# A change to a kernel

A Trainium2 kernel in raw Bass. Each change is traced through the code before it is run; then its result is given, and at the end why.

## The inputs

From the reference program:

~~~python
D_MODEL = 1024
BATCH = 1
SEQ = 1024
DEPTH = 1
N_MEM = 256
EPS = 1e-6
POOL_WINDOWS = (2, 4, 8, 16)
N_POOL_GROUPS = len(POOL_WINDOWS)
POOL_WIDTH = D_MODEL // 2
POOL_GC = POOL_WIDTH // N_POOL_GROUPS
FOX_HEADS = 8
FOX_DH = 64
FOX_WIDTH = FOX_HEADS * FOX_DH
Q_BLOCK = 128
GATE_WIDTH = 2 * D_MODEL
IN_SPLITS = (POOL_WIDTH, POOL_WIDTH + FOX_WIDTH, POOL_WIDTH + 2 * FOX_WIDTH,
             POOL_WIDTH + 3 * FOX_WIDTH, POOL_WIDTH + 3 * FOX_WIDTH + FOX_HEADS)
IN_COLS = POOL_WIDTH + 3 * FOX_WIDTH + FOX_HEADS + GATE_WIDTH
X_HEADS = 4
X_DH = 128
X_WIDTH = X_HEADS * X_DH
D_FF = ((8 * D_MODEL // 3 + 255) // 256) * 256
kernel_name = "hybrid_pool_fox_gated_block"
_drawn_inputs = setup_inputs
def setup_inputs(seed: int = 0) -> dict:
    key = jax.random.key(seed)
    ks = jax.random.split(key, 24)
    f32 = jnp.float32
    def nrm(k, shape, fan_in):
        return jax.random.normal(k, shape, f32) * (fan_in ** -0.5)
    def gain(k, shape):
        return 1.0 + 0.05 * jax.random.normal(k, shape, f32)
    L = DEPTH
    return {
        "x": jax.random.normal(ks[0], (BATCH, SEQ, D_MODEL), f32),
        "mem": jax.random.normal(ks[1], (BATCH, N_MEM, D_MODEL), f32),
        "norm_mix_g": gain(ks[2], (L, D_MODEL)),
        "w_in": nrm(ks[3], (L, D_MODEL, IN_COLS), D_MODEL),
        "b_forget": 3.0 + 0.5 * jax.random.normal(ks[4], (L, FOX_HEADS), f32),
        "b_gate": 0.02 * jax.random.normal(ks[5], (L, GATE_WIDTH), f32),
        "pool_w": nrm(ks[6], (L, N_POOL_GROUPS, POOL_GC, POOL_GC), POOL_GC),
        "pool_scale": gain(ks[7], (L, POOL_WIDTH)),
        "w_pool_out": nrm(ks[8], (L, POOL_WIDTH, D_MODEL), POOL_WIDTH),
        "w_fox_out": nrm(ks[9], (L, FOX_WIDTH, D_MODEL), FOX_WIDTH),
        "w_out": nrm(ks[10], (L, D_MODEL, D_MODEL), D_MODEL),
        "norm_x_g": gain(ks[11], (L, D_MODEL)),
        "norm_mem_g": gain(ks[12], (L, D_MODEL)),
        "w_xq": nrm(ks[13], (L, D_MODEL, X_WIDTH), D_MODEL),
        "w_xkv": nrm(ks[14], (L, D_MODEL, 2 * X_WIDTH), D_MODEL),
        "w_xo": nrm(ks[15], (L, X_WIDTH, D_MODEL), X_WIDTH),
        "norm_ffn_g": gain(ks[16], (L, D_MODEL)),
        "w_ffn_in": nrm(ks[17], (L, D_MODEL, 2 * D_FF), D_MODEL),
        "w_ffn_out": nrm(ks[18], (L, D_FF, D_MODEL), D_FF),
        "norm_final_g": gain(ks[19], (D_MODEL,)),
    }
def setup_inputs(seed=0):
    import zlib
    import numpy as np
    out = dict(_drawn_inputs(seed))
    spreads = {}
    factors = {'b_gate': 8.0, 'norm_x_g': 8.0, 'norm_mem_g': 7.502, 'norm_ffn_g': 8.0}
    for name, (base, spread) in spreads.items():
        noise = np.random.default_rng([zlib.crc32(name.encode()), seed]).standard_normal(out[name].shape)
        drawn = base * np.exp(spread * noise) if base else spread * noise
        out[name] = __import__('jax').numpy.asarray(drawn.astype(out[name].dtype))
    for name, factor in factors.items():
        out[name] = (out[name] * factor).astype(out[name].dtype)
    return out
~~~

## The kernel

This version passes the check below. Parts that the changes do not touch are left out, as marked.

~~~python
from contextlib import ExitStack
import concourse.bass as bass
from concourse import mybir
FP32 = mybir.dt.float32
F32R = mybir.dt.float32r
BF16 = mybir.dt.bfloat16
ALU = mybir.AluOpType
ACT = mybir.ActivationFunctionType
AX = mybir.AxisListType.X
P = 128
S = 1024
D = 1024
T = S // P
KD = D // P
HALF = 512
# ... lines 16 to 20 left out
HEADS, DH = 8, 64
PAIRS = HEADS // 2
# ... lines 23 to 40 left out
C_FO = C_PO + 4
C_WO = C_FO + 4
C_XK = C_WO + 14
C_XV = C_XK + 4
C_XQ = C_XV + 4
C_XO = C_XQ + 4
C_FF = C_XO + 4
N_CHUNKS = C_FF
XT_MEM, XT_CROSS = 0, 2
XO_ORDER = [(t, n) for half in range(2) for n in range(2) for t in range(4 * half, 4 * half + 4)]
XO_ADDED = {tn: 4 * T + i + 1 for i, tn in enumerate(XO_ORDER)}
XO_OUT = {tn: 21 + i + 1 for i, tn in enumerate(XO_ORDER)}
N_X, N_MEM, N_CROSS, N_FFN, N_OUT = 0, T, T + 2, 2 * T + 2, 3 * T + 2
OPS = ("B11", "B21", "B22", "T3", "T1", "T2", "T4")
# ... lines 55 to 70 stand in the diff
    if n >= C_XK:
        return n - 8
    return n - 6 if wo_product(n) == P3 else n
def raw_last(n):
    if C_XK <= n < C_XK + RAWS:
        return n - 4
    return n - 8 if wo_product(n) == P3 else n - RAWS
PAIRS_F = 2 * NJ
ORDER = ([(0, P1), (0, P2), (1, P1), (1, P2)] + [(0, q) for q in range(2, 7)] + [(1, q) for q in range(2, 7)]
# ... lines 80 to 137 left out
for part in range(8 * T):
# ... lines 139 to 179 left out
def build(nc, x, mem, norm_mix_g, w_in, b_forget, b_gate, pool_w, pool_scale, w_pool_out,
          w_fox_out, w_out, norm_x_g, norm_mem_g, w_xq, w_xkv, w_xo, norm_ffn_g, w_ffn_in,
          w_ffn_out, norm_final_g, out):
    x2, mem2, out2 = x[0], mem[0], out[0]
# ... lines 184 to 194 left out
    with ctx:
        def keep(name, shape, dt=FP32):
            return ctx.enter_context(nc.sbuf_tensor(name, shape, dt))
        def place(name, kb, shape, dt=FP32):
            with ExitStack() as st:
                if kb:
                    st.enter_context(nc.sbuf_tensor(f"under_{name}", [P, int(kb * 256)], FP32))
                return st.enter_context(nc.sbuf_tensor(name, shape, dt))
# ... lines 203 to 259 left out
        za = [place(f"za{m}", kb, [P, S]) for m, kb in enumerate((40, 44, 48, 52, 56, 60, 32, 180))]
# ... lines 261 to 263 left out
        negc = [place(f"negc{i}", kb, [P, S]) for i, kb in enumerate((112, 116, 108))]
        prob = [place(f"prob{i}", 120 + 8 * i, [P, 2, S]) for i in range(2)]
        prob_t = place("prob_t", 136, [P, 2, S])
        o_sb = place("o_sb", 144, [P, PAIRS, S])
        gf = [place(f"gf{m}", 4 * m, [P, S]) for m in range(KD)]
        o_kb = (160, 168, 80, 64)
        o_hi = [place(f"o_hi{p}", kb, [P, S], F32R) for p, kb in enumerate(o_kb)]
# ... lines 271 to 278 stand in the diff
        xn_m = place("xn_m", 160, [P, 2, D])
        mt_hi = place("mt_hi", 40, [P, KD, MEM], F32R)
        mt_lo = place("mt_lo", 48, [P, KD, MEM], F32R)
        xk_hi = place("xk_hi", 0, [P, XH, MEM], F32R)
# ... lines 283 to 333 left out
        hi_ready, lo_ready, w_used = sem("hi_ready"), sem("lo_ready"), sem("w_used")
# ... lines 335 to 338 left out
        xn_ready, xt_done, xt_hi, xt_lo = sem("xn_ready"), sem("xt_done"), sem("xt_hi"), sem("xt_lo")
# ... lines 340 to 342 left out
        f_step, negc_stored, t3_ready = sem("f_step"), sem("negc_stored"), sem("t3_ready")
# ... lines 344 to 346 left out
        d_in, mix_done, mix_hi, mix_lo = [sem(f"d_in{i}") for i in range(2)], sem("mix_done"), sem("mix_hi"), sem("mix_lo")
        g_in = [sem(f"g_in{i}") for i in range(2)]
        po_done, za_done, gf_in, gate_ready = sem("po_done"), sem("za_done"), [sem(f"gf_in{i}") for i in range(2)], sem("gate_ready")
        y_done, y_gated, z_sum, z_hi_ready, z_lo_ready = (sem("y_done"), sem("y_gated"), sem("z_sum"), sem("z_hi_ready"),
                                                          sem("z_lo_ready"))
        qk_in = [sem(f"qk_in{i}") for i in range(2)]
        qk_hi, qk_lo, q2_zeroed, negc_loaded = sem("qk_hi"), sem("qk_lo"), sem("q2_zeroed"), [sem(f"negc_loaded{i}") for i in range(3)]
        sc_done, sc_biased, exp_ready, inv_ready, prob_ready = (
            sem("sc_done"), sem("sc_biased"), sem("exp_ready"), sem("inv_ready"), sem("prob_ready"))
# ... lines 356 to 361 left out
        xr_loaded, bank_out, xr_added, out_ready, out_stored = (sem("xr_loaded"), sem("bank_out"), sem("xr_added"),
# ... lines 363 to 370 left out
        t_sum, unit_done, unit_hi, unit_lo = sem("t_sum"), sem("unit_done"), sem("unit_hi"), sem("unit_lo")
# ... lines 372 to 376 left out
        quad_in = {"B11": top_in, "B12": top_in, "B22": [sem(f"quad_in_B22{i}") for i in range(len(GROUPS))]}
# ... lines 378 to 405 left out
        def raw_of_chunk(n):
            q = wo_product(n)
            if q in WO_SUMS:
                return wo_sums[WO_SUMS[q]][:, 2 * HALF * (n % 2):2 * HALF * (n % 2 + 1)]
            return w_raw[n % RAWS][:]
        def z_tile(q, k):
            if q == "S1":
                return gf[4 + k][:, HALF:]
            if q == "S3":
# ... lines 415 to 421 stand in the diff
        wo_in = {"B12": (g_in[0], 144), "B22": (g_in[1], 144), "B11": (gf_in[0], 80), "B21": (gf_in[1], 80)}
        wo_summed, wo_summed_0 = def_ev, 4
        block = ctx.enter_context(nc.Block())
        def half_of(h):
            return slice(h * HALF, (h + 1) * HALF)
        def tile_of(t):
            return slice(t * P, (t + 1) * P)
        slot_hi = [w_hi[(C_XO + 1 + i // 2) % SLOTS][:, half_of(i % 2)] for i in range(6)] + [t[:, :] for t in late_hi]
# ... lines 430 to 434 left out
        def front_operand(g, q):
            if g in (2, 3) and q in (P1, P2):
                return e_raw[g - 2][0 if q == P1 else 1][:, :, :]
# ... lines 438 to 473 left out
        def token_sum(b, i):
            return (tok_3[:, b % 2, :], tok_t[:, b % 2, :], tok_t[:, 2, :], tok_t[:, 3, :])[i]
# ... lines 476 to 480 left out
        def _(sp):
            def load_raw(n):
                if n >= RAWS:
                    sp.wait_ge(lo_ready, raw_last(n) + 1)
                else:
                    sp.wait_ge(op_lo, N_FRONT)
                    sp.wait_ge(s_sum, 4 * NF)
                sp.dma_start(w_raw[n % RAWS][:], chunk_view(n)).then_inc(raw_loaded[n % RAWS], 16)
# ... lines 489 to 569 left out
            def load_gate(v):
# ... lines 571 to 573 left out
                sp.dma_start(g_st[:, v % 2, :], gate_dram[c][:, half_of(h)]).then_inc(g_in[v % 2], 16)
# ... lines 575 to 578 left out
            for u in range(PAIRS * T + 1):
# ... lines 580 to 582 left out
                if u == 2:
# ... lines 584 to 586 left out
                    for g in range(NG):
                        sp.dma_start(d_in_sb[:, g, :], d_dram[g]).then_inc(d_in[g // 2], 16)
                    sp.dma_start(pw_sb[:], pool_w.rearrange("g c d -> c g d")).then_inc(d_in[0], 16)
# ... lines 590 to 599 left out
                for part in (2 * u, 2 * u + 1):
                    if part in GATED_IN and GATED_IN[part] < 14:
                        load_gate(GATED_IN[part] + 2)
                if u == PAIRS * T:
                    sp.wait_ge(w_used, C_FO)
                    for i in range(4):
                        sp.wait_ge(c_stored[i], 16 * FST[i, LAST_PAIR])
                    for m in range(KD):
                        sp.dma_start(gf[m][:], gate_dram[KD + m]).then_inc(gf_in[m // 4], 16)
                if u in SPLIT_AT:
                    load_raw(SPLIT_AT[u] + 2)
# ... lines 611 to 628 stand in the diff
                if g >= 2:
                    sp.wait_ge(op_lo, N_FRONT + NTH[g - 2, P4] + 1)
                    sp.wait_ge(s_sum, 4 * NF + 4 * (g - 2) + 4)
                elif g == 1:
                    sp.wait_ge(lo_ready, C_FF)
                else:
                    sp.wait_ge(xn_ready, N_FFN)
# ... lines 636 to 649 left out
            def load_quad(q, i):
                two_, col = {"B11": (0, 0), "B12": (0, 1), "B21": (1, 0), "B22": (1, 1)}[q]
                sp.wait_ge(prod_done, N_FRONT + N_PROD - {"B11": 5, "B22": 4, "B12": 1, "B21": 0}[q])
# ... lines 653 to 674 left out
            for i in range(T - 2):
                sp.wait_ge(out_ready, i + 1)
                sp.dma_start(out2[tile_of(LAST[i]), :], y_out[i % 4][:]).then_inc(out_stored[i % 4], 16)
            sp.wait_ge(ss_ready, N_OUT + T + 4 + 1)
            sp.dma_start(out2[tile_of(LAST[T - 2]), :], y_last[0][:]).then_inc(out_stored[2], 16)
            for h in range(2):
                sp.wait_ge(out_ready, T - 1 + h)
                sp.dma_start(out2[tile_of(LAST[T - 1]), half_of(h)], y_last[1][:, half_of(h)]).then_inc(out_stored[3], 16)
# ... lines 683 to 685 left out
        def _(pool):
# ... lines 687 to 702 left out
            def split_lo(n):
                pool.wait_ge(hi_ready, n + 1)
                if n:
                    pool.wait_ge(lo_ready, n)
                nc.gpsimd.tensor_tensor(w_lo[n % SLOTS][:], w_raw[n % RAWS][:], w_hi[n % SLOTS][:].bitcast(FP32), ALU.subtract).then_inc(lo_ready, 1)
# ... lines 708 to 729 left out
            for t in range(4):
                pool.wait_ge(xn_ready, 4 + t + 1)
                nc.gpsimd.tensor_tensor(tok_f[:, t, :], x_t[4 + t][:, 0:HALF], x_t[t][:, 0:HALF], ALU.subtract).then_inc(t_sum, 1)
            nc.gpsimd.memset(f_w[:, :, HEADS:F_ROWS].bitcast(FP32), 0.0).then_inc(consts_set, 1)
            def token_less(t):
                pool.wait_ge(t_sum, t + 1)
                pool.wait_ge(unit_done, 8)
                if t == 3:
                    pool.wait_ge(xn_half, 5)
                nc.gpsimd.tensor_tensor(x_t[4 + t][:, 0:HALF], x_t[4 + t][:, HALF:], x_t[4 + t][:, 0:HALF],
                                        ALU.subtract).then_inc(t3_ready, 1)
# ... lines 741 to 744 left out
            for t in range(4):
                pool.wait_ge(unit_done, 12 + t + 1)
                nc.gpsimd.tensor_tensor(tok_f[:, t, :], x_t[4 + t][:, HALF:], tok_f[:, t, :], ALU.subtract).then_inc(t_sum, 1)
# ... lines 748 to 751 left out
            for t in range(4):
                pool.wait_ge(unit_done, 18 + t + 1)
                nc.gpsimd.tensor_tensor(tok_f[:, t, :], tok_f[:, t, :], x_t[t][:, HALF:], ALU.subtract).then_inc(t_sum, 1)
# ... lines 755 to 765 left out
            pool.wait_ge(op_lo, NTH1[LAST_PAIR - 1, P4] + 1)
# ... lines 767 to 777 left out
            split_lo(0)
            load_negc(3)
            load_negc(4)
            for n in (1, 2):
                split_lo(n)
            load_negc(5)
            load_negc(6)
            split_lo(3)
            load_negc(7)
# ... lines 787 to 819 stand in the diff
            load_gain(norm_x_g)
            for s in range(8):
                if s in POOL_SPLITS:
                    split_lo(C_XK + s + 2)
# ... lines 824 to 827 left out
            def w_sums(g):
                for half in range(2):
                    pool.wait_ge(pair_in[g % 2][half], 8 * NF + 16 * (g // 2 + 2))
                if g:
                    pool.wait_ge(op_lo, N_FRONT + NTH[g - 1, P6] + 1)
# ... lines 833 to 835 left out
                nc.gpsimd.tensor_tensor(s3, a11, a21, ALU.subtract).then_inc(s_sum, 1)
                pool.wait_ge(s_sum, 4 * NF + 4 * g + 1)
                nc.gpsimd.tensor_tensor(s2, a22, s3, ALU.subtract).then_inc(s_sum, 1)
                pool.wait_ge(s_sum, 4 * NF + 4 * g + 2)
                nc.gpsimd.tensor_tensor(s4, a12, s2, ALU.subtract).then_inc(s_sum, 1)
                nc.gpsimd.tensor_tensor(s1, s2, a11, ALU.add).then_inc(s_sum, 1)
            def hidden_sums(j):
# ... lines 843 to 847 left out
                nc.gpsimd.tensor_tensor(s3, a11, a21, ALU.subtract).then_inc(h_summed, 1)
                pool.wait_ge(h_summed, 4 * j + 1)
                nc.gpsimd.tensor_tensor(s2, a22, s3, ALU.subtract).then_inc(h_summed, 1)
                pool.wait_ge(h_summed, 4 * j + 2)
                nc.gpsimd.tensor_tensor(s4, a12, s2, ALU.subtract).then_inc(h_summed, 1)
# ... lines 853 to 855 left out
            for n in range(N_FFN, N_FFN + 6):
                rstd_of(n)
            for b in range(4):
                pool.wait_ge(xn_ready, N_FFN + 4 + b + 1)
# ... lines 860 to 865 stand in the diff
                if b:
                    pool.wait_ge(unit_done, 28 + 8 + 5 * (b - 1) + 4)
                pool.wait_ge(t_sum, 12 + 3 * b + 1)
                nc.gpsimd.tensor_tensor(t2, x22, t1, ALU.subtract).then_inc(t_sum, 1)
                if b:
                    pool.wait_ge(unit_done, 28 + 8 + 5 * (b - 1) + 5)
                pool.wait_ge(t_sum, 12 + 3 * b + 2)
                nc.gpsimd.tensor_tensor(t4, t2, x21, ALU.subtract).then_inc(t_sum, 1)
# ... lines 874 to 876 left out
            pool.wait_ge(xn_ready, N_OUT)
# ... lines 878 to 886 left out
            for k in range(NJ):
                pool.wait_ge(quad_in["B22"][group_of(k)], 16)
                pool.wait_ge(quad_in["B12"][group_of(k)], 32)
                pool.wait_ge(t_split, NJ + k + 1)
                nc.gpsimd.tensor_tensor(wq["B12"][:, k, :], wq["B22"][:, k, :], wq["B12"][:, k, :], ALU.subtract).then_inc(quad_sum, 1)
            for k in range(NJ):
                pool.wait_ge(t_split, 2 * NJ + k + 1)
                nc.gpsimd.tensor_tensor(wq["B12"][:, k, :], wq["B12"][:, k, :], wq["B11"][:, k, :], ALU.add).then_inc(quad_sum, 1)
            for k in range(NJ):
# ... lines 896 to 898 left out
                nc.gpsimd.tensor_tensor(wq["B11"][:, k, :], wq["B12"][:, k, :], wq["B21"][:, k, :], ALU.subtract).then_inc(quad_sum, 1)
            for k in range(NJ):
                pool.wait_ge(t_split, 4 * NJ + k + 1)
                pool.wait_ge(quad_sum, 2 * NJ + k + 1)
                nc.gpsimd.tensor_tensor(wq["B12"][:, k, :], wq["B22"][:, k, :], wq["B12"][:, k, :], ALU.subtract).then_inc(quad_sum, 1)
# ... lines 904 to 918 left out
        def _(act):
# ... lines 920 to 994 left out
            for n, (g, q) in enumerate(STAGE):
# ... lines 996 to 1055 left out
                if n == 40:
                    act.wait_ge(consts_set, 7)
                    nc.scalar.activation(ident_b[:, 0:P], ident[:], ACT.Copy).then_inc(consts_set, 1)
                    nc.scalar.activation(mask_b[:, 0:P], mask[:], ACT.Copy).then_inc(consts_set, 1)
                if n == 0:
                    front_square(7)
            def pv_copy(v):
# ... lines 1063 to 1066 left out
                nc.scalar.activation(o_sb[:, v // T, tile_of(v % T)], ps[:, 6, 0:P], ACT.Copy).then_inc(pv_copied, 1)
            def o_hi_of(p):
                act.wait_ge(pv_copied, T * (p + 1))
                nc.scalar.activation(o_hi[p][:], o_sb[:, p, :], ACT.Copy).then_inc(o_hi_ready, 1)
            for u in range(PAIRS * T + 1):
# ... lines 1072 to 1077 left out
                def copy_groups(part):
                    for g, (a, j0, n) in part:
                        act.wait_ge(pt_done, groups_before(u - 1) + g + 1)
                        nc.scalar.activation(prob_t[:, a, j0 * P:(j0 + n) * P], ps[:, 4 + g % 2, 0:n * P],
                                             ACT.Copy).then_inc(pt_copied, 1)
# ... lines 1083 to 1091 left out
                for m in MIXED_IN.get(u, ()):
                    g, h = divmod(m, 2)
                    act.wait_ge(mix_done, m + 1)
                    nc.scalar.activation(d_hi[:, g, half_of(h)], ps[:, MIX_BANK[m % 3], :], ACT.Copy,
# ... lines 1096 to 1100 left out
                if u in SPLIT_AT and u < PAIRS * T:
                    split_hi(SPLIT_AT[u])
                if u in (27, 28, 29):
                    o_hi_of(u - 27)
            pv_copy(PAIRS * T - 1)
            o_hi_of(PAIRS - 1)
# ... lines 1107 to 1126 stand in the diff
            split_hi(C_WO + 7)
            z_hi_of("S3", 2)
            split_hi(C_WO + 8)
            act.wait_ge(mem_loaded, 32)
            for t in range(2):
                square(N_MEM + t, mem_in[:, t, :], xn_m[:, t, :])
            split_hi(C_WO + 9)
# ... lines 1134 to 1140 stand in the diff
            def square_residual(t, n0, added, junk):
                act.wait_ge(xr_added, added)
                square(n0 + t, xr[:, t, :], junk)
            for s in range(10):
                if s >= 2:
                    xt_hi_of(XT_CROSS + s - 2, cross_banks(s - 2), hx_hi[:, :, tile_of(s - 2)])
# ... lines 1147 to 1151 left out
                if s in (2, 4):
                    act.wait_ge(w_used, C_XK + s)
                    nc.scalar.activation(xk_hi[:, s - 2:s, :], ps[:, s // 2 - 1, :].rearrange("p (h m) -> p h m", m=MEM),
                                         ACT.Copy).then_inc(kv_hi, 1)
                if s == 8:
                    act.wait_ge(w_used, C_XQ)
                    for t in range(2):
                        nc.scalar.activation(xv_hi[:, t, :], ps[:, 4 + t, :], ACT.Copy).then_inc(kv_hi, 1)
            def xpt_hi_of(h, half):
                act.wait_ge(xpt_done, 2 * h + half + 1)
                nc.scalar.activation(xpt_hi[:], ps[:, 4:6, :], ACT.Copy).then_inc(xpt_hi_ready, 1)
            def xo_hi_of(h, half):
                act.wait_ge(xpv_done, 2 * h + half + 1)
                nc.scalar.activation(xo_hi[:, h, half_of(half)], ps[:, 6 + half, :], ACT.Copy).then_inc(xo_hi_ready, 1)
            def xq_hi_of(h, half):
                if half:
                    act.wait_ge(w_used, C_XQ + h + 1)
                else:
                    act.wait_ge(xq_done, h + 1)
                nc.scalar.activation(xq_hi[:, half_of(half)], ps[:, half, :], ACT.Copy).then_inc(xq_hi_ready, 1)
# ... lines 1172 to 1311 left out
        def _(dve):
            def split_lo(n, lag=0):
                dve.wait_ge(hi_ready, n + 1)
                if lag:
                    dve.wait_ge(lo_ready, n)
                nc.vector.tensor_tensor(w_lo[n % SLOTS][:], raw_of_chunk(n), w_hi[n % SLOTS][:].bitcast(FP32), ALU.subtract).then_inc(lo_ready, 1)
            def normalise(n, dst, src, gains, done, by=gain):
                dve.wait_ge(rstd_ready, n + 1)
                if gains:
                    dve.wait_ge(gain_in, 16 * gains)
                else:
                    dve.wait_ge(mix_gain, 2)
                nc.vector.scalar_tensor_tensor(out=dst, in0=src, scalar=rstd[:, n:n + 1], in1=by[:],
                                               op0=ALU.mult, op1=ALU.mult).then_inc(done, 1)
            def minus_hi(out, a, hi, done):
                nc.vector.tensor_tensor(out, a, hi.bitcast(FP32), ALU.subtract).then_inc(done, 1)
# ... lines 1328 to 1538 left out
            def pool_gated(v):
# ... lines 1540 to 1542 left out
                else:
                    dve.wait_ge(w_used, C_PO + v // 4 + 1)
                dve.wait_ge(g_in[v % 2], 16 * (v // 2 + 1))
                nc.vector.tensor_tensor(za[c][:, half_of(h)], ps[:, 7, :], g_st[:, v % 2, :], ALU.mult).then_inc(za_done, 1)
# ... lines 1547 to 1549 left out
            for u in range(PAIRS * T + 1):
                p, i = divmod(u, T)
                b, n = u % 2, (i + 1) * P
                for a in range(2 if u < PAIRS * T else 0):
                    h = 2 * p + a
                    dve.wait_ge(sc_done, 2 * u + a + 1)
# ... lines 1556 to 1574 left out
                for m in MIXED_IN.get(u, ()):
                    g, h = divmod(m, 2)
                    dve.wait_ge(mix_hi, m + 1)
                    nc.vector.scalar_tensor_tensor(out=d_lo[:, g, half_of(h)], in0=ps[:, MIX_BANK[m % 3], :],
                                                   scalar=ps_scale[:, g:g + 1], in1=d_hi[:, g, half_of(h)].bitcast(FP32),
                                                   op0=ALU.mult, op1=ALU.subtract).then_inc(mix_lo, 1)
# ... lines 1581 to 1583 left out
                    pool_gated(GATED_IN[2 * u + 1])
                if i < 4 and u < 3 * T and i - 1 in SPLIT_HI:
                    e, a0, a1 = SPLIT_HI[i - 1]
                    qk_lo_of(p + 1, e, (qk_st if p else qk_first)[:, e % 2, :], a0, a1)
                if u in (27, 28, 29):
# ... lines 1589 to 1599 stand in the diff
                    m = 2 * j + c
                    if c == 0:
                        dve.wait_ge(y_done, j + 1)
                    else:
                        dve.wait_ge(w_used, C_FO + j + 1)
                    if m < 6:
                        dve.wait_ge(gf_in[m // 4], 64)
                    else:
                        dve.wait_ge(gate_ready, m - 5)
                    nc.vector.tensor_tensor(gf[m][:], two(y_bank(c, 0, j)), gf[m][:], ALU.mult).then_inc(y_gated, 1)
                split_lo(C_FO + 3 + j, lag=j == 0)
                for m in (2 * j, 2 * j + 1):
# ... lines 1612 to 1628 stand in the diff
                else:
                    dve.wait_ge(w_used, C_WO + 2 * p + 2)
                if last:
# ... lines 1632 to 1667 stand in the diff
                add(4, 0, t, 4 + t, 0, 18 + 2 * t, 0)
            split_lo(C_WO + 12)
            split_lo(C_WO + 13)
            for t in range(4):
                add(5, 4, t, t, 1, 25 + t, 9 + t)
            split_lo(C_XK)
            for t in range(2):
                xt_lo_of(XT_MEM + t, 4 + 2 * t, mt_hi[:, :, tile_of(t)], mt_lo[:, :, tile_of(t)])
            split_lo(C_XK + 1)
            for t in range(4):
                add(6, 0, t, 4 + t, 0, 29 + t, 18 + 2 * t, ALU.subtract)
# ... lines 1679 to 1706 left out
            def probabilities(h, half):
                g = 2 * h + half
                dve.wait_ge(xs_done, g + 1)
                t4 = slice(4 * half, 4 * half + 4)
# ... lines 1711 to 1715 left out
                nc.vector.tensor_scalar(x_nmax[:, h, t4], x_max[:, h, t4], -XDH ** -0.5, None, ALU.mult).then_inc(xs_nmax, 1)
# ... lines 1717 to 1719 left out
                nc.vector.reciprocal(x_inv[:, h, t4], x_sum[:, h, t4]).then_inc(xs_inv, 1)
# ... lines 1721 to 1744 left out
            def add_cross(t, n):
                dve.wait_ge(bank_out, XO_OUT[t, n])
                dve.wait_ge(xr_added, WO_ADDED)
                nc.vector.tensor_tensor(xr[:, t, half_of(n)], ps[:, t, :], xr[:, t, half_of(n)], ALU.add).then_inc(xr_added, 1)
            for t in range(4):
                add_cross(t, 0)
            def operand_lo(n):
                dve.wait_ge(op_hi, N_FRONT + n + 1)
                minus_hi(by_k(slot_lo[n % RING]), operand(*ORDER[n]), by_k(slot_hi[n % RING]), op_lo)
            def unit_lo_of(u):
                q, t, bank = unit_of(u)
                dve.wait_ge(unit_hi, 28 + u + 1)
                minus_hi(hf_lo[q][:, :, tile_of(t)], by_k(ps[:, bank, :]), hf_hi[q][:, :, tile_of(t)], unit_lo)
            def normalise_a(t):
                normalise(N_FFN + t, xn_a4[t][:], xr[:, t, :], 3, xn_ready, gain_f)
            def normalise_b(b):
                if b >= 2:
                    dve.wait_ge(t_sum, 12 + 3 * (b - 2) + 2)
                    dve.wait_ge(t3_ready, 4 + b - 1)
                    dve.wait_ge(unit_done, 28 + 8 + 5 * (b - 2) + 1)
# ... lines 1765 to 1772 stand in the diff
            for t in range(1, 4):
                add_cross(t, 1)
                normalise_a(t - 1)
            add_cross(4, 0)
# ... lines 1777 to 1790 left out
            normalise_b(0)
            for u in range(6, 8):
                unit_lo_of(u)
            token_less_b(0)
            add_cross(6, 1)
            normalise_b(1)
            add_cross(7, 1)
            token_less_b(1)
            operand_lo(2)
            for b in range(4):
                for i in range(5):
# ... lines 1802 to 1815 stand in the diff
                nc.vector.tensor_tensor(hq[:, i, :], hq[:, i, :], gbuf[:, i, :], ALU.mult).then_inc(hid_ready, 1)
            def bank_of(g, q):
                return ps[:, NTH[g, q] % 8, :]
            def evict(g, q):
# ... lines 1820 to 1822 left out
                if q == P2:
                    dve.wait_ge(prod_done, N_FRONT + NTH[g, P2] + 1)
# ... lines 1825 to 1828 left out
                    nc.vector.tensor_tensor(c11, bank_of(g, P2), p1, ALU.add).then_inc(ev, 1)
                    if up:
                        multiplied(j, 0, EV["C11", g])
                if q == P6:
                    dve.wait_ge(prod_done, N_FRONT + NTH[g, P6] + 1)
                    nc.vector.tensor_tensor(u2_sb[:], bank_of(g, P6), p1, ALU.add).then_inc(ev, 1)
                    dve.wait_ge(ev, EV["U2", g])
                    nc.vector.tensor_tensor(u3_sb[:], bank_of(g, P7), u2_sb[:], ALU.add).then_inc(ev, 1)
                    nc.vector.tensor_tensor(u2_sb[:], bank_of(g, P5), u2_sb[:], ALU.add).then_inc(ev, 1)
                    dve.wait_ge(ev, EV["U3", g])
                    nc.vector.tensor_tensor(c22, bank_of(g, P5), u3_sb[:], ALU.add).then_inc(ev, 1)
                    dve.wait_ge(ev, EV["U4", g])
                    nc.vector.tensor_tensor(c12, bank_of(g, P3), u2_sb[:], ALU.add).then_inc(ev, 1)
# ... lines 1842 to 1844 left out
                if q == P4:
                    dve.wait_ge(prod_done, N_FRONT + NTH[g, P4] + 1)
                    nc.vector.tensor_tensor(c21, u3_sb[:], bank_of(g, P4), ALU.subtract).then_inc(ev, 1)
# ... lines 1848 to 1948 left out
        def _(pe):
# ... lines 1950 to 2150 left out
            for u in range(PAIRS * T + 1):
# ... lines 2152 to 2154 left out
                if u < PAIRS * T:
# ... lines 2156 to 2158 left out
                    for a in range(2):
# ... lines 2160 to 2173 left out
                        last.then_inc(sc_done, 1)
# ... lines 2175 to 2188 left out
            def fox_group(j, c, h, k0, k1):
# ... lines 2190 to 2194 left out
                if h and k1 == 4:
                    last.then_inc(y_done if c == 0 else w_used, 1)
            pe.wait_ge(sc_biased, 2 * PAIRS * T)
            pe.wait_ge(lo_ready, C_FO + 1)
            pe.wait_ge(o_lo_ready, PAIRS - 1)
# ... lines 2200 to 2204 left out
            pe.wait_ge(o_lo_ready, PAIRS)
# ... lines 2206 to 2208 left out
            pe.wait_ge(pv_copied, PAIRS * T)
            pe.wait_ge(za_done, 2 * KD)
            for j in range(1, 4):
                pe.wait_ge(lo_ready, C_FO + j + 1)
# ... lines 2213 to 2217 left out
            for n in range(C_WO, C_XK):
                p, i = divmod(n - C_WO, 2)
                q = WO_ORDER[p]
                k0, h = WO_LEFT[q]
# ... lines 2222 to 2228 stand in the diff
                    if i == 0 and q in WO_BANK_FREE:
                        first, step = WO_BANK_FREE[q]
                        pe.wait_ge(xr_added, first + step * t)
                    tokens = slice(h * HALF + t * P, h * HALF + (t + 1) * P)
                    for r in range(2):
                        last = mm3(ps[:, bank + t, :], z_hi[:, k0 + 2 * i + r, tokens], z_lo[:, k0 + 2 * i + r, tokens],
                                   w_hi[n % SLOTS][:, half_of(r)], w_lo[n % SLOTS][:, half_of(r)],
                                   i == 0 and r == 0 and not onto, i == 1 and r == 1, onto)
                    if t == 3:
                        last.then_inc(w_used, 1)
                    elif i == 1:
                        last.then_inc(bank_out, 1)
                if (q, i) == (P4, 0):
                    for t in range(2):
                        pe.wait_ge(xn_ready, N_MEM + t + 1)
# ... lines 2244 to 2246 left out
            def cross_tile(t):
                pe.wait_ge(xn_ready, N_CROSS + t + 1)
# ... lines 2249 to 2252 left out
            for s in range(8):
                n = C_XK + s
                pe.wait_ge(lo_ready, n + 1)
# ... lines 2256 to 2268 left out
                last.then_inc(w_used, 1)
                if s >= 1:
                    cross_tile(s - 1)
            def xq_quarter(h, q):
                half = q // 2
                n = C_XQ + h
                if q == 0:
                    pe.wait_ge(lo_ready, n + 1)
# ... lines 2277 to 2281 left out
                if q % 2:
                    last.then_inc(w_used if half else xq_done, 1)
# ... lines 2284 to 2403 left out
            def product(n):
# ... lines 2405 to 2410 left out
                else:
                    e, was = ORDER[n - 8]
# ... lines 2413 to 2477 left out
~~~

## The check

Each version is built for the chip and then run in the instruction-level simulator with its race detector on. The run must end, and the outputs must be finite and agree with the reference within bounds. A version can fail by a data race, a semaphore race, a deadlock, NaN or inf, wrong values, a read of memory that it has not written, or a refusal by the build. The simulator fills memory that was never written with NaN and refuses most reads of bytes that still belong to an earlier tile. The race detector takes semaphore waits and drains, with what follows from them, as order. Queue order serves between TensorE's matmuls and transposes, except in the row-tile case below; on another engine it does not order a compute instruction's write after an earlier compute instruction's read, whatever the distance. It also counts as data races, when nothing orders them, two engines on one PSUM bank and 32-partition quadrant, reads included; two matmuls from different row tiles of one tiling mode into one bank and quadrant; and two Pool instructions in which different Q7 cores both read or both write the same 16 partitions, the cores being counted from each operand's start partition. A wait on an engine's compute instruction covers its earlier compute instructions. Most reads of SBUF or PSUM bytes last written under another tensor's name are refused, padding included.

## Change 1, to the kernel above

~~~diff
--- before.py
+++ after.py
@@ -55,16 +55,17 @@
 P1, P2, P3, P7, P5, P6, P4 = range(7)
 WO_ORDER = (P1, P2, P6, P5, P7, P3, P4)
 WO_SUMS = {P6: "T2", P5: "T1", P7: "T3", P4: "T4"}
-WO_SUMMED = {"T3": 0, "T1": 2, "T2": 4, "T4": 6}
+WO_SUMMED = {"T1": 0, "T2": 2, "T3": 4, "T4": 6}
 WO_ROWS = {P1: (0, 0), P2: (4, 0), P3: (4, HALF)}
 WO_LEFT = {P1: (0, 0), P2: (4, 0), P6: (0, 1), P5: (4, 0), P7: (0, 0), P3: (0, 1), P4: (4, 1)}
-WO_LO = {P1: 0, P2: 4, P6: 8, P5: 12, P7: 16, P3: 20, P4: 4}
+WO_LO = {P1: (2, 4), P2: (6, 10), P6: (8, 12), P5: (14, 16), P7: (18, 20), P3: (22, 24), P4: (6, 10)}
 WO_BANK_FREE = {P6: (1, 1), P5: (5, 1), P7: (9, 1), P3: (13, 1), P4: (18, 2)}
 WO_ADDED = 32
 Z_ADDED = (1, 2, 3, 4, 5, 6, 11, 12)
-Z_SUMS = {("S1", 0): 7, ("S1", 1): 8, ("S3", 0): 9, ("S3", 1): 10, ("S2", 0): 13, ("S2", 1): 14, ("S1", 2): 15, ("S1", 3): 16,
-          ("S2", 2): 17, ("S2", 3): 18, ("S3", 2): 19, ("S3", 3): 20, ("S4", 0): 21, ("S4", 1): 22, ("S4", 2): 23, ("S4", 3): 24}
-Z_PARTS = {"S2": 8, "S1": 12, "S3": 16, "S4": 20}
+Z_SUMS = {("S1", 0): 7, ("S1", 1): 8, ("S2", 0): 9, ("S2", 1): 10, ("S1", 2): 13, ("S1", 3): 14, ("S2", 2): 15, ("S2", 3): 16,
+          ("S3", 0): 17, ("S3", 1): 18, ("S3", 2): 19, ("S3", 3): 20, ("S4", 0): 21, ("S4", 1): 22, ("S4", 2): 23, ("S4", 3): 24}
+Z_SPLIT = (1, 2, 3, 4, 5, 6, 9, 10)
+Z_PARTS = {"S2": (7, 8, 11, 12), "S1": (13, 14, 15, 16), "S3": (17, 18, 19, 20), "S4": (21, 22, 23, 24)}
 def wo_product(n):
     return WO_ORDER[(n - C_WO) // 2] if C_WO <= n < C_XK else None
 def raw_before(n):
@@ -271,8 +272,9 @@
         o_lo = [place(f"o_lo{p}", kb + 4, [P, S], F32R) for p, kb in enumerate(o_kb)]
         z_hi = place("z_hi", 96, [P, KD, S], F32R)
         z_lo = place("z_lo", 128, [P, KD, S], F32R)
-        wo_b11 = place("wo_b11", 160, [P, 4 * HALF])
-        wo_sums = {q: place(f"wo_{q}", kb, [P, 4 * HALF]) for q, kb in (("T4", 32), ("T1", 40), ("T2", 48), ("T3", 56))}
+        wo_b22 = place("wo_b22", 48, [P, 4 * HALF])
+        wo_sums = {q: place(f"wo_{q}", kb, [P, 4 * HALF]) for q, kb in (("T4", 32), ("T3", 40), ("T2", 56), ("T1", 88))}
+        s2_first = place("s2_first", 36, [P, 2 * HALF])
         xr = place("xr", 64, [P, T, D])
         gain = place("gain", 168, [P, D])
         mem_in = place("mem_in", 172, [P, 2, D])
@@ -415,7 +417,7 @@
                 return gf[k][:, HALF:]
             if q == "S4":
                 return gf[4 + k][:, 0:HALF]
-            return gf[k][:, 0:HALF] if k < 2 else za[7][:, HALF * (k - 2):HALF * (k - 1)]
+            return (s2_first if k < 2 else za[7])[:, half_of(k % 2)]
         def z_part(z, q, k):
             k0, h = {"S2": (0, 1), "S1": (4, 0), "S3": (0, 0), "S4": (0, 1)}[q]
             return z[:, k0 + k, HALF * h:HALF * (h + 1)]
@@ -611,18 +613,20 @@
             def load_quadrant(q, dst, k0, c0):
                 view = w_out[k0 * P:(k0 + 4) * P, c0:c0 + HALF].rearrange("(k p) n -> p k n", p=P)
                 sp.dma_start(dst[:].rearrange("p (k n) -> p k n", n=HALF), view).then_inc(wo_in[q][0], 16)
+            sp.wait_ge(sc_done, 2 * PAIRS * T)
+            load_quadrant("B11", wo_sums["T1"], 0, 0)
             sp.wait_ge(z_sum, Z_ADDED[1])
-            load_quadrant("B12", wo_sums["T1"], 0, HALF)
+            load_quadrant("B12", wo_sums["T3"], 0, HALF)
             load_raw(C_WO + 1)
             sp.wait_ge(z_sum, Z_ADDED[3])
-            load_quadrant("B22", wo_sums["T2"], 4, HALF)
+            load_quadrant("B22", wo_b22, 4, HALF)
             load_raw(C_WO + 2)
-            sp.wait_ge(w_used, C_WO)
-            load_quadrant("B11", wo_b11, 0, 0)
             load_raw(C_WO + 3)
-            sp.wait_ge(z_sum, Z_ADDED[7])
+            load_raw(C_WO + 10)
+            load_raw(C_WO + 11)
+            sp.wait_ge(z_sum, Z_SUMS["S4", 3])
             load_quadrant("B21", wo_sums["T4"], 4, 0)
-            for n in range(C_WO + 4, C_FF):
+            for n in range(C_WO + 12, C_FF):
                 if wo_product(n) not in WO_SUMS:
                     load_raw(n)
             def load_pair(g):
@@ -787,33 +791,17 @@
             split_lo(4)
             split_lo(5)
             split_lo(6)
-            def part_of(t, i):
-                return t[:, 2 * HALF * i:2 * HALF * (i + 1)]
             def load_gain(g):
                 pool.dma_start(gain[:], g.broadcast_to([P, D])).then_inc(gain_in, 16)
-            t1, t2, t3, t4 = (wo_sums[q] for q in ("T1", "T2", "T3", "T4"))
-            pool.wait_ge(z_sum, Z_ADDED[5])
-            for q in ("B12", "B22"):
-                pool.wait_ge(wo_in[q][0], wo_in[q][1])
-            for i in range(2):
-                nc.gpsimd.tensor_tensor(part_of(t3, i), part_of(t2, i), part_of(t1, i), ALU.subtract).then_inc(wo_summed, 1)
             pool.wait_ge(w_used, C_WO)
-            for t in range(T):
+            for t in range(6):
                 pool.dma_start(xr[:, t, :], x2[tile_of(t), :]).then_inc(xr_loaded, 16)
-            pool.wait_ge(wo_in["B11"][0], wo_in["B11"][1])
-            for i in range(2):
-                pool.wait_ge(wo_summed, wo_summed_0 + WO_SUMMED["T3"] + i + 1)
-                nc.gpsimd.tensor_tensor(part_of(t1, i), part_of(t1, i), part_of(wo_b11, i), ALU.subtract).then_inc(wo_summed, 1)
-            for i in range(2):
-                pool.wait_ge(wo_summed, wo_summed_0 + WO_SUMMED["T1"] + i + 1)
-                nc.gpsimd.tensor_tensor(part_of(t2, i), part_of(t2, i), part_of(t1, i), ALU.subtract).then_inc(wo_summed, 1)
             for t in range(2):
                 pool.dma_start(mem_in[:, t, :], mem2[tile_of(t), :]).then_inc(mem_loaded, 16)
             load_gain(norm_mem_g)
-            pool.wait_ge(wo_in["B21"][0], wo_in["B21"][1])
-            for i in range(2):
-                pool.wait_ge(wo_summed, wo_summed_0 + WO_SUMMED["T2"] + i + 1)
-                nc.gpsimd.tensor_tensor(part_of(t4, i), part_of(t2, i), part_of(t4, i), ALU.subtract).then_inc(wo_summed, 1)
+            pool.wait_ge(lo_ready, C_WO + 8)
+            for t in range(6, T):
+                pool.dma_start(xr[:, t, :], x2[tile_of(t), :]).then_inc(xr_loaded, 16)
             for n in range(N_MEM, N_CROSS):
                 rstd_of(n)
             pool.wait_ge(xn_ready, N_CROSS)
@@ -860,6 +848,10 @@
                 x11, x21 = xn_a4[b][:, 0:HALF], xn_a4[b][:, HALF:]
                 x12, x22 = xn_b2[b % 2][:, 0:HALF], xn_b2[b % 2][:, HALF:]
                 t1, t2, t4 = (token_sum(b, i) for i in (1, 2, 3))
+                if b == 2:
+                    pool.wait_ge(unit_done, 28 + 8 + 2)
+                    pool.wait_ge(t3_ready, 4 + b)
+                    nc.gpsimd.tensor_tensor(token_sum(b, 0), x22, x12, ALU.subtract).then_inc(t3_ready, 1)
                 if b >= 2:
                     pool.wait_ge(unit_done, 28 + 8 + 5 * (b - 2) + 3)
                 nc.gpsimd.tensor_tensor(t1, x12, x11, ALU.subtract).then_inc(t_sum, 1)
@@ -1107,20 +1099,23 @@
             for m in (6, 7):
                 act.wait_ge(gf_in[1], 64)
                 nc.scalar.activation(gf[m][:], gf[m][:], ACT.Sigmoid, bias=bg[:, KD + m:KD + m + 1]).then_inc(gate_ready, 1)
+            def z_hi_of(q, chunks, ks=range(4)):
+                if chunks:
+                    act.wait_ge(w_used, C_WO + chunks)
+                for k in ks:
+                    act.wait_ge(z_sum, Z_SUMS[q, k])
+                    nc.scalar.activation(z_part(z_hi, q, k), z_tile(q, k), ACT.Copy).then_inc(z_hi_ready, 1)
             for j in range(4):
                 split_hi(C_FO + 3 + j)
                 for m in (2 * j, 2 * j + 1):
                     act.wait_ge(z_sum, Z_ADDED[m])
                     to = slice(0, HALF if m < 4 else S)
                     nc.scalar.activation(z_hi[:, m, to], gf[m][:, to], ACT.Copy).then_inc(z_hi_ready, 1)
-            def z_hi_of(q, chunks):
-                act.wait_ge(w_used, C_WO + chunks)
-                for k in range(4):
-                    act.wait_ge(z_sum, Z_SUMS[q, k])
-                    nc.scalar.activation(z_part(z_hi, q, k), z_tile(q, k), ACT.Copy).then_inc(z_hi_ready, 1)
+                if j == 2:
+                    z_hi_of("S2", 0, range(2))
             split_hi(C_WO + 3)
-            z_hi_of("S2", 0)
             split_hi(C_WO + 4)
+            z_hi_of("S2", 0, range(2, 4))
             split_hi(C_WO + 5)
             z_hi_of("S1", 4)
             split_hi(C_WO + 6)
@@ -1134,7 +1129,7 @@
             z_hi_of("S4", 6)
             for n in range(C_WO + 10, C_XK + 1):
                 split_hi(n)
-            act.wait_ge(lo_ready, C_WO + 8)
+            act.wait_ge(lo_ready, C_WO + 10)
             for t in range(2):
                 xt_hi_of(XT_MEM + t, 4 + 2 * t, mt_hi[:, :, tile_of(t)])
             split_hi(C_XK + 1)
@@ -1589,11 +1584,26 @@
                     o_lo_of(u - 27)
             def z_total(q, k):
                 dve.wait_ge(z_sum, Z_SUMS[q, k] - 1)
-                dve.wait_ge(z_lo_ready, 4 + k + 1)
+                dve.wait_ge(z_lo_ready, Z_SPLIT[5 if k < 2 else 7])
                 a11, a21, a12, a22 = (gf[i + k][:, half_of(h)] for i in (0, 4) for h in (0, 1))
                 a, b, op = {"S1": (a21, a22, ALU.add), "S2": (z_tile("S1", k), a11, ALU.subtract),
                             "S3": (a11, a21, ALU.subtract), "S4": (a12, z_tile("S2", k), ALU.subtract)}[q]
                 nc.vector.tensor_tensor(z_tile(q, k), a, b, op).then_inc(z_sum, 1)
+            def z_lo_of(q, ks=range(4)):
+                for k in ks:
+                    dve.wait_ge(z_hi_ready, Z_PARTS[q][k])
+                    minus_hi(z_part(z_lo, q, k), z_tile(q, k), z_part(z_hi, q, k), z_lo_ready)
+            def wo_total(q):
+                t, b12 = wo_sums[q], wo_sums["T3"]
+                a, b = {"T1": (b12, t), "T2": (wo_b22, wo_sums["T1"]), "T3": (wo_b22, b12), "T4": (wo_sums["T2"], t)}[q]
+                for was in {"T1": ("B11", "B12"), "T2": ("B22",), "T3": (), "T4": ("B21",)}[q]:
+                    dve.wait_ge(wo_in[was][0], wo_in[was][1])
+                if q == "T2":
+                    dve.wait_ge(z_sum, Z_ADDED[5])
+                for i in range(2):
+                    dve.wait_ge(wo_summed, wo_summed_0 + WO_SUMMED[q] + i)
+                    part = slice(2 * HALF * i, 2 * HALF * (i + 1))
+                    nc.vector.tensor_tensor(t[:, part], a[:, part], b[:, part], ALU.subtract).then_inc(wo_summed, 1)
             o_lo_of(PAIRS - 1)
             for j in range(4):
                 for c in range(2):
@@ -1612,17 +1622,17 @@
                     dve.wait_ge(y_gated, m + 1)
                     nc.vector.tensor_tensor(gf[m][:], gf[m][:], za[m][:], ALU.add).then_inc(z_sum, 1)
                 for m in (2 * j, 2 * j + 1):
-                    dve.wait_ge(z_hi_ready, m + 1)
+                    dve.wait_ge(z_hi_ready, Z_SPLIT[m])
                     to = slice(0, HALF if m < 4 else S)
                     minus_hi(z_lo[:, m, to], gf[m][:, to], z_hi[:, m, to], z_lo_ready)
+                if j == 1:
+                    wo_total("T1")
                 if j == 2:
-                    for q in ("S1", "S3"):
+                    for q in ("S1", "S2"):
                         for k in range(2):
                             z_total(q, k)
-            def z_lo_of(q, ks=range(4)):
-                for k in ks:
-                    dve.wait_ge(z_hi_ready, Z_PARTS[q] + k + 1)
-                    minus_hi(z_part(z_lo, q, k), z_tile(q, k), z_part(z_hi, q, k), z_lo_ready)
+                    wo_total("T2")
+                    z_lo_of("S2", range(2))
             def add(p, bank, t, xt, n, count, last, op=ALU.add):
                 if t < 3:
                     dve.wait_ge(bank_out, 3 * p + t + 1)
@@ -1632,36 +1642,39 @@
                     dve.wait_ge(xr_added, last)
                 half = xr[:, xt, half_of(n)]
                 nc.vector.tensor_tensor(half, half, ps[:, bank + t, :], op).then_inc(xr_added, 1)
-            for q, k in (("S2", 0), ("S2", 1), ("S1", 2), ("S1", 3), ("S2", 2), ("S2", 3)):
-                z_total(q, k)
             split_lo(C_WO + 3)
-            z_lo_of("S2", range(2))
+            for q in ("S1", "S2"):
+                for k in range(2, 4):
+                    z_total(q, k)
             split_lo(C_WO + 4)
-            dve.wait_ge(xr_loaded, 16 * T)
+            z_lo_of("S2", range(2, 4))
+            dve.wait_ge(xr_loaded, 16 * 6)
             for t in range(4):
                 add(0, 0, t, t, 0, t + 1, 0)
-            z_lo_of("S2", range(2, 4))
             split_lo(C_WO + 5)
             for t in range(4):
                 add(1, 4, t, t, 0, 5 + t, t + 1)
             z_lo_of("S1")
             split_lo(C_WO + 6)
-            for k in range(2, 4):
+            wo_total("T3")
+            split_lo(C_WO + 7)
+            for k in range(4):
                 z_total("S3", k)
-            split_lo(C_WO + 7)
             for t in range(4):
                 add(2, 0, t, t, 1, 9 + t, 0)
             z_lo_of("S3")
             split_lo(C_WO + 8)
             for k in range(4):
                 z_total("S4", k)
-            for t in range(2):
-                normalise(N_MEM + t, xn_m[:, t, :], mem_in[:, t, :], 1, xn_ready)
             split_lo(C_WO + 9)
+            dve.wait_ge(xr_loaded, 16 * T)
             for t in range(4):
                 add(3, 4, t, 4 + t, 1, 13 + t, 0)
             z_lo_of("S4")
             split_lo(C_WO + 10)
+            wo_total("T4")
+            for t in range(2):
+                normalise(N_MEM + t, xn_m[:, t, :], mem_in[:, t, :], 1, xn_ready)
             split_lo(C_WO + 11)
             for t in range(4):
                 add(4, 0, t, 4 + t, 1, 17 + 2 * t, 13 + t)
@@ -1765,8 +1778,9 @@
                 normalise(N_FFN + 4 + b, xn_b2[b % 2][:], xr[:, 4 + b, :], 3, xn_ready, gain_f)
             def token_less_b(b):
                 dve.wait_ge(xn_ready, N_FFN + 4 + b + 1)
-                if b >= 2:
+                if b == 3:
                     dve.wait_ge(unit_done, 28 + 8 + 5 * (b - 2) + 2)
+                    dve.wait_ge(t3_ready, 4 + b)
                 nc.vector.tensor_tensor(token_sum(b, 0), xn_b2[b % 2][:, HALF:], xn_b2[b % 2][:, 0:HALF],
                                         ALU.subtract).then_inc(t3_ready, 1)
             add_cross(0, 1)
@@ -1802,14 +1816,15 @@
                     unit_lo_of(8 + 5 * b + i)
                     if (b, i) == (2, 0):
                         token_less_b(3)
+                    if b == 3 and i:
+                        operand_lo(4 + i)
                 if b == 1:
                     operand_lo(3)
-                if b < 2:
-                    normalise_b(b + 2)
                 if b == 0:
-                    token_less_b(2)
-                for n in ((), (), (4, 5), (6, 7, 8))[b]:
-                    operand_lo(n)
+                    normalise_b(2)
+                    normalise_b(3)
+                if b == 2:
+                    operand_lo(4)
             def multiplied(j, i, waits):
                 dve.wait_ge(ev, waits)
                 dve.wait_ge(silu_ready, 4 * j + (1, 2, 4, 3)[i])
@@ -2222,7 +2237,7 @@
                 bank = 4 if q in (P2, P5, P3) else 0
                 onto = q in (P6, P7, P3)
                 pe.wait_ge(lo_ready, n + 1)
-                pe.wait_ge(z_lo_ready, WO_LO[q] + 2 * i + 2)
+                pe.wait_ge(z_lo_ready, WO_LO[q][i])
                 if (q, i) in ((P1, 0), (P2, 0)):
                     pe.wait_ge(y_gated, 6 if q == P1 else 8)
                 for t in range(4):
~~~

### Trace

1. The hunks, in order.
   - The tables `WO_SUMMED`, `WO_LO` and `Z_SUMS` are renumbered. `Z_SPLIT` is new and `Z_PARTS` becomes explicit.
   - Placement: `wo_b11` goes, `wo_b22` (48) and `s2_first` (36) come, and T1 moves to 88, T3 to 40, T2 to 56.
   - `z_tile` for S2 uses `s2_first` or za[7].
   - SP: B11 is loaded first, behind `sc_done`. B22 goes to `wo_b22`, B21 waits for `Z_SUMS["S4", 3]`, and chunks C_WO+10 and C_WO+11 load early.
   - Pool: the W_out sums are removed and the xr loads split 6 + 2. A `token_sum(2, 0)` is added.
   - Act: the S2 high parts of k0,1 are pulled forward, and the wait before mt becomes `C_WO + 10`.
   - DVE: `wo_total` is new, and z sums, splits, normalise and `operand_lo` are reordered.
   - PE: the `z_lo_ready` wait is indexed by i.

2. z_sum order on DVE. The first three j trips add m = 0..5, giving 1..6. At j=2, S1 k0,1 give 7,8 and S2 k0,1 give 9,10. At j=3, m = 6,7 give 11,12, which matches `Z_ADDED`. Then S1 k2,3 give 13,14, S2 15,16, S3 17..20 and S4 21..24. Every entry of `Z_SUMS` agrees.

3. z_hi_ready and z_lo_ready. Act copies m = 0..5 (1..6), S2 k0,1 (7,8), m = 6,7 (9,10), S2 k2,3 (11,12), S1 13..16, S3 17..20, S4 21..24. DVE follows the same sequence with `minus_hi`. `P2: (6, 10)` covers chunks 4,5 then 6,7; `P6: (8, 12)` covers S2; P5, P7 and P3 take S1, S3 and S4. The counts hold.

4. Do the new placements collide? Each is checked in KiB.
   - T3 at 40..48 is za0 and za1. Its B12 load waits for z_sum 2, so both are read.
   - `wo_b22` at 48..56 is za2 and za3, and its load waits for z_sum 4.
   - T2 at 56..64 is za4 and za5, and `dve.wait_ge(z_sum, Z_ADDED[5])` precedes its write.
   - T4 at 32..40 covers za6 and `s2_first`. z_sum 24 comes after the last S2 read in S4, and DVE's S2 low parts followed Act's copies.
   - T1 at 88..96 is xr tiles 6 and 7. Those loads wait for `lo_ready, C_WO + 8`, which is the split of C_WO+7, the last T1 chunk, and T2's read of T1 is earlier on DVE.

   The earlier tenants of 36..40 and 88..96 are in left-out lines. The printed overlaps are ordered.

5. `wo_total` operands are SBUF fp32 on DVE. T1 = B12 − B11, T2 = B22 − T1, T3 = B22 − B12 written over B12 after T1 has used it, and T4 = T2 − B21. The wait for `wo_summed_0 + WO_SUMMED[q] + i` orders each pair behind its predecessor. The mt tiles at 40..56 wait for `lo_ready, C_WO + 10`, past the T3 splits. This part is sound.

6. The semaphore of the moved B11 load. `wo_in` is unchanged: `"B11": (gf_in[0], 80)`. The same semaphore counts the gate loads: `sp.dma_start(gf[m][:], gate_dram[KD + m]).then_inc(gf_in[m // 4], 16)`, so m = 0..3 give 64. The DVE consumer is `dve.wait_ge(gf_in[m // 4], 64)`. Formerly B11 was issued after `sp.wait_ge(w_used, C_WO)`. That count needs all the fox products, and the last of them on PE depend on DVE's gate work, so the four gate loads had been observed. Does anything order the new B11 load behind DVE's wait of 64?

7. SP by hand at the end of the u loop. At u = 32 it waits for `w_used, C_FO` and `c_stored`, issues gf[0..7], possibly a `load_raw`, then `sp.wait_ge(sc_done, 2 * PAIRS * T)` and B11. sc_done reaches 64 at PE's last score, u = 31, which reads nothing of gf. So this wait can already be met when the gate loads have only been issued.

8. Could the `load_raw` at u = 32 do the ordering? `SPLIT_AT` is left out. The next explicit load is C_WO+1, so this one is at most chunk C_WO = C_FO+4. A chunk of P1 waits for the split of n − RAWS. `RAWS` is also left out, but the +2 in `load_raw(SPLIT_AT[u] + 2)` points to 2, hence the split of C_FO+2. DVE's j loop starts at C_FO+3 with `lag=j == 0`, which marks the preceding split as another engine's. Pool's printed splits end with `split_lo(6)` and show no wait on gf_in. Act's printed gf wait is on `gf_in[1]`, a different semaphore. Nothing printed makes SP wait for gf_in[0] at 64.

9. Consequence. Five DMAs of 16 are in flight on gf_in[0], and DVE waits for 64 of a possible 80. The Trainium skill's page "DMA: Bandwidth & Descriptors" warns that two DMAs in flight sharing a semaphore let the later one's early engine completions fill the earlier one's count, and that completion is not FIFO per issuing engine. B11's 16 can stand in for part of gf[0]..gf[3]. The wait of 64 can be met by different increments, and DVE may then multiply a partly landed gate tile. DVE's later wait for 80 in `wo_total("T1")` is exact but comes after the m = 0..3 reads.

10. The other shared counts. B12 on g_in[0] waits for z_sum 2, which DVE reaches only after its reads of za0 and za1 and its g_in waits. B22 on g_in[1] follows z_sum 4. B21 on gf_in[1] follows z_sum 24, after Act and DVE waited for 64. Only B11 is exposed.

11. Deadlock. T1 at j=1 needs B11 and B12, and B12 needs z_sum 2 from j=0. T2 at j=2 needs B22, behind z_sum 4 and `load_raw(C_WO + 1)`, whose split DVE issues in an earlier trip if RAWS is 2. No cycle shows.

12. The tail. Pool's `token_sum(2, 0)` sits behind unit_done 38 and `t3_ready, 4 + b` = 6, meaning both DVE token sums are done. It increments to 7, and DVE's b=3 waits for `4 + b` = 7. The two writers of t3_ready are therefore chained. `normalise_b(3)` moves up: it waits for t_sum 17, t3_ready 6 and unit_done 42, while DVE has by then run only unit_lo 8..12. Whether PE's unit 42 needs more is left out, so this stays open.

13. Weighing. The shared gf_in[0] with B11 no longer held behind the gate reads is structural and met right after the attention loop, ahead of the tail. The forecast is a semaphore race on `gf_in[0]`, with a data race on gf as its possible companion.

Verdict before the run: it fails with a semaphore race (chance of passing: 8 in 100).

### Result

The version failed with a semaphore race.

~~~text
SemaphoreRace: DVE (I-5576) waits for semaphore $156 gf_in0 >= 64, which can be met by SP (I-328) (incremented it to 16), SP (I-329) (incremented it to 32), SP (I-330) (incremented it to 48), SP (I-331) (incremented it to 64) and also by SP (I-329) (incremented it to 32), SP (I-330) (incremented it to 48), SP (I-331) (incremented it to 64), SP (I-339) (incremented it to 80): on hardware the wait may pass after either.
~~~

## Trying a fix

Steps 6 to 9 found this: in the message, B11 (SP I-339, count 80) can stand in for gf[0] (I-328) when DVE I-5576 waits for `gf_in0 >= 64`. B11 must be issued after DVE's first such wait; `y_gated` at 1 shows that.

~~~diff
--- before.py
+++ after.py
@@ -615,4 +615,5 @@
                 sp.dma_start(dst[:].rearrange("p (k n) -> p k n", n=HALF), view).then_inc(wo_in[q][0], 16)
             sp.wait_ge(sc_done, 2 * PAIRS * T)
+            sp.wait_ge(y_gated, 1)
             load_quadrant("B11", wo_sums["T1"], 0, 0)
             sp.wait_ge(z_sum, Z_ADDED[1])
~~~

DVE's first `y_gated` increment follows its wait for 64, so B11's increment comes after that wait and the four it counted; the waits for m = 1..3 are covered too. No deadlock is added: SP's next wait, z_sum 2, already needs `y_gated` 2, and T1 is summed only at j = 1. The remaining risk is a hidden second fault, above all in left-out tenants of 36..40 and 88..96 or the reordered tail. Chance of passing: 77 in 100.

The patched version passed the check.

The pass confirms that ordering B11 after DVE's first wait for 64 removes the race; it was not run on a chip. The patch cures the fault and gives up B11's overlap with gf[0] to gf[3] landing and the first gate product. The cause's "must be issued after DVE's first such wait" is too strong: `sp.wait_ge(gf_in[0], 64)` before B11 would order it after the counted increments. That I-328 is gf[0] and I-339 is B11 follows from the counts: gf[0] makes the first 16, and the fifth increment makes the 80 that `wo_in["B11"]` names.

## Why change 1 failed

For a wait for at least a count, an increment that the wait did not count is safe when it is ordered after that wait, or after the increments that the wait counted; B11's was ordered after neither. The Trainium skill's page "DMA: Bandwidth & Descriptors" gives the ground for it.

Before the change, B11 stood behind `sp.wait_ge(z_sum, Z_ADDED[3])`, z_sum 4, which DVE reaches after its waits for gf[0] to gf[3]. A chip could multiply a stale gate tile (not run).

The trace in hindsight. The forecast was right, by the real cause: steps 6 to 9 decided it, and 4 × 16 = 64 and 5 × 16 = 80 recount.

Step 8 is false in "Pool's printed splits end with `split_lo(6)`": `split_lo(C_XK + s + 2)` is printed later on Pool. The finding does not rest on it. Step 12's "only unit_lo 8..12" also leaves out units 6 and 7, which DVE runs before in `for u in range(6, 8):`.

Step 6 credits the old order to "all the fox products", whose waits are partly left out. The printed protection is z_sum 4, from `Z_ADDED[3]`. Steps 4 and 8 also leaned on left-out lines, step 8 on a guess of RAWS.

The doubts of steps 4, 11 and 12 are settled by the patched version's pass, with those lines unchanged, as far as the check goes. The data race on gf named in step 13 was not reported; the patch removes its cause too.

To carry over. When a DMA load is moved earlier and its semaphore also counts other loads, check that the new wait before it still proves that the smaller count on that semaphore was already waited for or reached.
